# Two-layer trunk with differential, latent and gated delta-rule attention

A Trainium2 kernel in Tile, and a series of changes to it. Each change is traced through the code, then its result is given.

The kernel keeps activations transposed and runs its projections as three F32R matmuls of high and low parts, which `split` prepares on the scalar and vector engines. Layer 0 normalises the input, builds rotary tables and runs a pooling branch beside differential attention. Layer 1 runs latent attention from `mla_qkv` and a gated delta-rule scan in `gdn_half`, both multiplied by gates that `gate_proj` stores in DRAM scratch. Generators interleave these phases through `step`, and tagged tiles in SBUF pools and eight PSUM banks (`BANKS`) pass data between engines. Tile derives waits from the tiles' reads and writes and from slot reuse.

## The inputs

The reference program's inputs, by name, type and shape:

~~~text
x: float32 [1, 1024, 1024]
p: float32 [2, 1, 1024, 256]
positions: int32 [1, 1024]
norm_g: float32 [2, 1024]
ple_w_gate: float32 [2, 1024, 1024]
ple_w_proj: float32 [2, 256, 1024]
ev_w_in: float32 [1, 1024, 3584]
ev_pool_w: float32 [1, 4, 64, 64]
ev_pool_scale: float32 [1, 256]
ev_q_norm: float32 [1, 64]
ev_k_norm: float32 [1, 64]
ev_lambda: float32 [1, 4, 64]
ev_subln: float32 [1, 128]
ev_w_out: float32 [1, 1024, 1024]
od_w_in: float32 [1, 1024, 3016]
od_q_a_norm: float32 [1, 256]
od_w_uq: float32 [1, 256, 768]
od_kv_a_norm: float32 [1, 128]
od_w_ukv: float32 [1, 128, 1024]
od_q_norm: float32 [1, 192]
od_k_norm: float32 [1, 192]
od_conv_w: float32 [1, 4, 1536]
od_a_log: float32 [1, 4]
od_dt_bias: float32 [1, 4]
od_o_norm: float32 [1, 128]
od_w_out: float32 [1, 1024, 1024]
~~~

## The kernel

This version passes the check below. Parts that the changes do not touch are left out, as marked.

~~~python
import math
from contextlib import ExitStack
import numpy as np
import concourse.bass as bass
import concourse.tile as tile
from concourse import mybir
from concourse._compat import with_exitstack
F32 = mybir.dt.float32
F32R = mybir.dt.float32r
I32 = mybir.dt.int32
AF = mybir.ActivationFunctionType
ALU = mybir.AluOpType
AX = mybir.AxisListType
PSUM = bass.MemoryType.PSUM
DRAM = bass.MemoryType.DRAM
EPS = 1e-6
NEG = -1e30
P = 128
T_ = 1024
D = 1024
NT = T_ // P
KC = D // P
C_ID, C_MASK, C_ONE, C_LE, C_GT, C_INVF, C_ICNT, C_IW = 0, 128, 640, 768, 896, 1024, 1064, 1096
C_END = 1098
LAM_INIT = 0.8 - 0.6 * math.exp(0.0)
BANKS = dict(acc=2, s=2, tr=1, o=1, x=2)
WINDOWS = (2, 4, 8, 16)
ROOT = (8.0 / 3) ** 4
def constant_table():
# ... lines 30 to 37 left out
    f32 = np.power(np.float32(10000.0), -np.arange(32, dtype=np.float32) * np.float32(2.0 / 64))
    c[:, C_INVF:C_INVF + 40] = np.concatenate([f8, f32])[None, :]
    for b in range(2):
        for p in range(P):
            w = WINDOWS[2 * b + p // 64]
            c[p, C_ICNT + 16 * b:C_ICNT + 16 * b + 16] = 1.0 / np.minimum(np.arange(16) + 1, w)
            c[p, C_IW + b] = 1.0 / w
    return c
@with_exitstack
def trunk_kernel(ctx, tc, a, out, layers=2):
    nc = tc.nc
    v, s, g, pe, dma = nc.vector, nc.scalar, nc.gpsimd, nc.tensor, nc.sync
    cp = ctx.enter_context(tc.tile_pool(name="const", bufs=1))
    wp = ctx.enter_context(tc.tile_pool(name="weights", bufs=9))
    pp = ctx.enter_context(tc.tile_pool(name="psum", bufs=2, space=PSUM))
    dp = ctx.enter_context(tc.tile_pool(name="scratch", bufs=1, space=DRAM))
    uid = [0]
    pools = {}
    def nm(p):
        uid[0] += 1
        return f"{p}{uid[0]}"
    def open_pool(name, side="left"):
        st = ExitStack()
        p = st.enter_context(tc.tile_pool(name=name, bufs=1, side=side, reuse_waits="tile"))
        return st, p
    def T(tag, bufs, shape=(512,), dt=F32, pool=None, parts=P):
        return (pool or pools["y"]).tile([parts, *shape], dt, tag=tag, bufs=bufs, name=nm(tag))
    def S(tag, n, bufs=4):
        return pools["sm"].tile([P, n], F32, tag="s_" + tag, bufs=bufs, name=nm(tag))
    def bank(tag):
        return pp.tile([P, 512], F32, tag=tag, bufs=BANKS[tag], name=nm(tag))
    def xt():
        return T("x", 32, dt=F32R, pool=pools["x"])
    cst = cp.tile([P, C_END], F32, name="cst")
    ident = cst[:, C_ID:C_ID + P]
    ones = cst[:, C_ONE:C_ONE + P]
    LE, GT = cst[:, C_LE:C_LE + P], cst[:, C_GT:C_GT + P]
    def vec(pool, name, ap, n):
        t = pool.tile([P, n], F32, name=name)
        dma.dma_start(t, ap)
        return t
    def row(pool, name, ap, n):
        t = pool.tile([P, n], F32, name=name)
        dma.dma_start(t, ap.partition_broadcast(P))
        return t
    def rsqrt(x, n, tag):
# ... lines 84 to 90 left out
        return y
    def mean_rsqrt(ss, n, width, tag):
        m = S(tag + "m", n, 2)
        v.tensor_scalar(m, ss, ROOT / width, ROOT * EPS, ALU.mult, ALU.add)
        return rsqrt(m, n, tag)
    def copy(i, out_, in_):
        if i % 2 == 0:
            s.copy(out_, in_)
        else:
            v.tensor_copy(out_, in_)
    def split(hi, lo, src, scale=None):
        if scale is None:
            s.copy(hi, src)
            v.tensor_tensor(out=lo, in0=src, in1=hi.bitcast(F32), op=ALU.subtract)
        else:
            s.activation(hi, src, AF.Identity, scale=scale)
            v.scalar_tensor_tensor(out=lo, in0=src, scalar=scale, in1=hi.bitcast(F32),
                                   op0=ALU.mult, op1=ALU.subtract)
    def mm3(ps, lh, ll, rh, rl, first, last):
        pe.matmul(ps, lh, rh, start=first, stop=False)
        pe.matmul(ps, lh, rl, start=False, stop=False)
        pe.matmul(ps, ll, rh, start=False, stop=last)
    def stage(src):
        raw = wp.tile([P, 512], F32, tag="raw", bufs=4, name=nm("raw"))
        dma.dma_start(raw, src)
        return raw
    def wload(ap, c0, n, nk=KC, row=0):
        res = []
        for k in range(row, row + nk):
            raw = wp.tile([P, 512], F32, tag="raw", bufs=4, name=nm("raw"))[:, :n]
            hi = wp.tile([P, 512], F32R, tag="hi", name=nm("wh"))[:, :n]
            lo = wp.tile([P, 512], F32R, tag="lo", name=nm("wl"))[:, :n]
            dma.dma_start(raw, ap[k * P:(k + 1) * P, c0:c0 + n])
            split(hi, lo, raw)
            res.append((hi, lo))
        return res
    def proj_tok(act, w, t, n, ps):
        h, c = divmod(t, 4)
        sl = slice(c * P, c * P + P)
        for k in range(len(w)):
            xh, xl = act[k][h]
            mm3(ps[:, :n], xh[:, sl], xl[:, sl], w[k][0][:, :n], w[k][1][:, :n], k == 0, k == len(w) - 1)
    def proj_T(act, w, j, h, ps, order=None):
        sl = slice(j * P, j * P + P)
        ks = order or list(range(len(w)))
        for i, k in enumerate(ks):
            xh, xl = act[k][h]
            mm3(ps, w[k][0][:, sl], w[k][1][:, sl], xh, xl, i == 0, i == len(ks) - 1)
    def token_rstd(sums):
        ps = bank("o")
        for c in range(4):
            pe.matmul(ps[:, c:c + 1], sums[:, c * P:(c + 1) * P], ones[:, 0:1], start=True, stop=True)
        return mean_rsqrt(ps[:, 0:4], 4, D, "tok")
    def token_row(dst, cols, dg):
# ... lines 145 to 148 left out
        s.copy(dst, ps)
    def rope_tables(pool, lo, n, tmp, tab=None):
        ct, st = [(tab or pool.tile)([P, NT, 2 * n], F32, name=nm(i)) for i in ("cos", "sin")]
        acc = st.rearrange("p t n -> p (t n)")[:, 0:NT * n]
        fr = ct.rearrange("p t n -> p (t n)")[:, 0:NT * n]
        ang, part, ti = tmp(F32), tmp(F32), tmp(I32)
        for t in range(NT):
            v.tensor_scalar(ang[:, t * n:(t + 1) * n], cst[:, C_INVF + lo:C_INVF + lo + n], posf[:, t:t + 1], None, ALU.mult)
        for i in range(3):
            if i < 2:
                v.tensor_scalar(part.bitcast(I32), ang.bitcast(I32), -65536, None, ALU.bitwise_and)
                v.tensor_tensor(out=ang, in0=ang, in1=part, op=ALU.subtract)
                src = part
            else:
                src = ang
            for c, cj in enumerate(TURN_PARTS):
                v.tensor_scalar(ti, src, cj, None, ALU.mult)
                v.scalar_tensor_tensor(out=fr, in0=src, scalar=cj, in1=ti, op0=ALU.mult, op1=ALU.subtract)
                if i == 0 and c == 0:
                    v.tensor_copy(acc, fr)
                else:
                    v.tensor_tensor(out=acc, in0=acc, in1=fr, op=ALU.add)
        tab = []
        for shift, t in ((0.0, ang), (0.25, part)):
            v.tensor_scalar(t, acc, shift, None, ALU.add)
            v.tensor_copy(ti, t)
            v.tensor_tensor(out=t, in0=t, in1=ti, op=ALU.subtract)
            v.tensor_scalar(t, t, 0.4999999, -0.4999999, ALU.min, ALU.max)
            s.activation(t, t, AF.Sin, scale=2.0 * math.pi)
            tab.append(t.rearrange("p (t f) -> p t f", f=n))
        for half in range(2):
            g.tensor_copy(ct[:, :, half * n:(half + 1) * n], tab[1])
        g.tensor_scalar(st[:, :, 0:n], tab[0], -1.0, None, ALU.mult)
        g.tensor_copy(st[:, :, n:2 * n], tab[0])
        return ct, st
    def rope(eng, x, tmp, ct, st, groups, n):
        nt = x.shape[1]
        def tb(t, lo, hi):
            return t[:, :, lo:hi].unsqueeze(2).to_broadcast([P, nt, groups, hi - lo])
# ... lines 188 to 190 left out
        eng.tensor_tensor(out=x, in0=x, in1=tmp, op=ALU.add)
    def softmax_rows(mms, w, scale, m):
        pm = T(f"p{m}", PBUFS[m], (PW[0],))
        prev = -NEG
# ... lines 195 to 206 left out
        return pm, sums
    def attend(pm, nblk, vals, ps, banks=("tr",)):
        def product(c, pt):
            for blk in range(4 * c, min(4 * c + 4, nblk)):
                pe.matmul(ps, pt[:, (blk % 4) * P:(blk % 4 + 1) * P], vals(blk), start=blk == 0, stop=blk == nblk - 1)
# ... lines 212 to 223 left out
    def scratch(n):
        return [[dp.tile([P, 512], F32, name=f"{n}_{k}_{h}") for h in range(2)] for k in range(KC)]
# ... lines 226 to 228 left out
    rstd = [cp.tile([P, NT], F32, name=f"rstd{i}") for i in range(2)]
    hrstd = [cp.tile([P, NT], F32, name=f"hrstd{i}") for i in range(2)]
    def set_rstd(layer, h, r):
        v.tensor_copy(rstd[layer][:, 4 * h:4 * h + 4], r)
        v.tensor_scalar(hrstd[layer][:, 4 * h:4 * h + 4], r, 0.5, None, ALU.mult)
# ... lines 234 to 236 left out
    PW, PBUFS = [T_ + 16], {0: 2, 1: 1}
# ... lines 238 to 243 left out
    npos = cp.tile([P, 48], F32, name="npos")
# ... lines 245 to 252 left out
    def load_x(h, k, sums):
        raw = slots[h][k]
        dma.dma_start(raw, a["xT"][k * P:(k + 1) * P, h * 512:(h + 1) * 512])
        hi, lo = xt(), xt()
        split(hi, lo, raw, ng[:, k:k + 1])
        hn[k][h] = (hi, lo)
        if k == 0:
            s.activation(sums, raw, AF.Square)
        else:
            sq = T("z", 2)
            s.activation(sq, raw, AF.Square)
            v.tensor_tensor(out=sums, in0=sums, in1=sq, op=ALU.add)
    def finish_x(h, sums):
        set_rstd(0, h, token_rstd(sums))
        token_row(rrow[h], rstd[0][:, 4 * h:4 * h + 4], T("sq", 3))
    L = T_ + 16
# ... lines 269 to 271 left out
    def pool_in(ps, j, h):
        if j < 2:
            v.tensor_tensor(out=px[j][:, 16 + 512 * h:528 + 512 * h], in0=ps, in1=rrow[h], op=ALU.mult)
            return
        ag, th = pg[2 * (j - 2) + h], T("z", 2)
        v.tensor_tensor(out=ag, in0=ps, in1=rrow[h], op=ALU.mult)
        s.activation(th, ag, AF.Tanh, scale=0.5)
        v.scalar_tensor_tensor(out=ag, in0=th, scalar=1.0, in1=ag, op0=ALU.add, op1=ALU.mult)
    sums = [T("o", 2) for _ in range(2)]
    first, w_pool = [bank(n) for n in ("acc", "acc", "s", "s")], []
    for k in range(KC):
        load_x(0, k, sums[0])
        w_pool += wload(a["ev_w_in"], 0, 512, row=k, nk=1)
        for j in range(4):
            q = slice(j * P, j * P + P)
            mm3(first[j], w_pool[k][0][:, q], w_pool[k][1][:, q], *hn[k][0], k == 0, k == KC - 1)
    second = [bank(n) for n in ("x", "x", "tr")]
    dma.dma_start(cst[:, P:C_END], a["cst"][:, P:C_END])
    for k in range(KC):
        load_x(1, k, sums[1])
        for j in range(3):
            q = slice(j * P, j * P + P)
            mm3(second[j], w_pool[k][0][:, q], w_pool[k][1][:, q], *hn[k][1], k == 0, k == KC - 1)
        if k == 2:
            finish_x(0, sums[0])
        if k > 3:
            pool_in(first[k - 4], k - 4, 0)
    finish_x(1, sums[1])
    second.append(bank("acc"))
    proj_T(hn, w_pool, 3, 1, second[3])
    for j in range(4):
        pool_in(second[j], j, 1)
    rtmp = T("g", 3, (3, 64))
    rtmp = [rtmp[:, i, :] for i in range(3)]
    cos0, sin0 = rope_tables(yp, 0, 8, lambda dt: rtmp.pop().bitcast(dt),
                             lambda shape, dt, name: T("pt", 2, shape[1:], dt))
    lvt = T("o", 2)[:, 0:256]
    dma.dma_start(lvt, a["ev_lambda"].rearrange("o a b -> (o a b)").partition_broadcast(P))
    neglam = yp.tile([P, 1], F32, name="neglam")
    ld, le = S("ld", 2), S("le", 2)
    for i in range(2):
        v.tensor_tensor_reduce(out=lvt[:, 128 * i:128 * i + 64], in0=lvt[:, 128 * i:128 * i + 64],
                               in1=lvt[:, 128 * i + 64:128 * i + 128], scale=1.0, scalar=0.0,
                               op0=ALU.mult, op1=ALU.add, accum_out=ld[:, i:i + 1])
    s.activation(le, ld, AF.Exp)
    v.scalar_tensor_tensor(out=neglam, in0=le[:, 1:2], scalar=-LAM_INIT, in1=le[:, 0:1], op0=ALU.add, op1=ALU.subtract)
    grow = yp.tile([P, 2, 16], F32, name="grow")
    gcol = yp.tile([P, 2], F32, name="gcol")
    v.memset(gcol, 1.0)
    cosq, sinq = [[yp.tile([P, NT, 16], F32, name=nm(n)) for _ in range(2)] for n in ("cosq", "sinq")]
    for j, n in enumerate(("ev_q_norm", "ev_k_norm")):
        dma.dma_start(grow[:, j, :], a[n].rearrange("o d -> (o d)")[0:16].partition_broadcast(P))
        for lo in (0, 64):
# ... lines 325 to 334 left out
    pw = yp.tile([P, 2, P], F32, name="pw")
# ... lines 336 to 341 left out
        def shift_add(dst, src, sh, lo):
            g.tensor_tensor(out=dst[lo:P, sh:L], in0=src[lo:P, sh:L], in1=src[lo:P, 0:L - sh], op=ALU.add)
            g.memset(dst[lo:P, 0:sh], 0.0)
# ... lines 345 to 361 left out
    def even_proj(hd, st):
# ... lines 363 to 394 left out
        def transposes(h):
            Q, K = T("Q", 3, (4, 512), F32R), T("K", 4, (2, 512), F32R)
# ... lines 397 to 425 left out
    def even_attn(hd, st):
        o, ss, fac, prob = [None] * 2, [None] * 2, {}, {}
        def scores(i):
            h, c = divmod(i, 4)
            if c == 0:
                o[h], ss[h] = T("o", 2), S("oss", 4)
            w = (i + 1) * P
            qs = slice(c * P, c * P + P)
            pr = []
            for m in range(2):
                def mms(cc, n, ps, m=m):
                    q, k = st["Q"][h], st["K"][cc]
                    pe.matmul(ps[:, 0:n], q[:, m, qs], k[:, m, 0:n], start=True, stop=False)
                    pe.matmul(ps[:, 0:n], q[:, 2 + m, qs], k[:, m, 0:n], start=False, stop=True)
                pr.append(softmax_rows(mms, w, 0.125, m))
            (p0, s0), (p1, s1) = pr
            r0, r1, cc = S("r0", 1), S("r1", 1), S("cc", 1)
            v.reciprocal(r1, s1)
            v.reciprocal(r0, s0)
            v.tensor_scalar(cc, r1, s0, neglam, ALU.mult, ALU.mult)
            v.scalar_tensor_tensor(out=p0[:, 0:w], in0=p1[:, 0:w], scalar=cc, in1=p0[:, 0:w], op0=ALU.mult, op1=ALU.add)
            fac[i], prob[i] = r0, p0
        def values(i):
# ... lines 449 to 451 left out
            attend(prob[i], i + 1, lambda blk: st["V"][blk // 4][:, (blk % 4) * P:(blk % 4 + 1) * P], po, ("tr", "x"))
            s.activation(o[h][:, qs], po, AF.Identity, scale=fac[i])
            s.activation(T("th", 2, (P,)), o[h][:, qs], AF.Square, accum_out=ss[h][:, c:c + 1])
            if c < 3:
                return
            r = mean_rsqrt(ss[h], 4, 128, "on")
            v.tensor_tensor(out=r, in0=r, in1=hrstd[0][:, 4 * h:4 * h + 4], op=ALU.mult)
            for c in range(4):
                qs = slice(c * P, c * P + P)
                v.scalar_tensor_tensor(out=o[h][:, qs], in0=o[h][:, qs], scalar=r[:, c:c + 1], in1=st["G"][h][:, qs],
                                       op0=ALU.mult, op1=ALU.mult)
        def finish(h):
            tr = bank("tr")
            for c in range(4):
                qs = slice(c * P, c * P + P)
                pe.transpose(tr[:, qs], o[h][:, qs], ident)
            ct = T("sq", 3)
            s.activation(ct, tr, AF.Identity, scale=subln)
            dma.dma_start(cat[0][2 + hd][h], ct)
        for i in range(NT):
            scores(i)
            if i:
                values(i - 1)
            if i == 6:
                finish(0)
            yield
        values(NT - 1)
        yield
        finish(1)
        yield
    def ple_proj(layer, slot, outs):
        pT = [[None, None] for _ in range(2)]
        for h in range(2):
            for k in range(2):
                hi, lo = slot(), slot()
                split(hi, lo, stage(a["pT"][layer, k * P:(k + 1) * P, h * 512:(h + 1) * 512]))
                pT[k][h] = (hi, lo)
        yield
        for gq in range(2):
            w = wload(a["ple_w_proj"][layer], 512 * gq, 512, nk=2)
            for j in range(4):
                for h in range(2):
                    ps, t = bank("acc"), outs()
                    proj_T(pT, w, j, h, ps)
                    copy(h * (1 - layer), t, ps)
                    dma.dma_start(ple[layer][4 * gq + j][h], t)
                yield
    def fresh():
        return dict(Q=[], K=[], V=[], G=[])
    def step(*gens):
        for it in gens:
            next(it, None)
    st = fresh()
# ... lines 505 to 522 left out
    ystack.close()
    def out_stage(layer, w_out, res, nxt, beside=None):
        stk, pools["y"] = open_pool(f"out{layer}")
        pools["sm"] = pools["y"] if layer == 0 else gp
        ca = [[None, None] for _ in range(KC)]
        order = [0, 1, 2, 3, 4, 5, 6, 7] if layer == 0 else [4, 5, 6, 7, 0, 1, 2, 3]
        def load_cat(h):
            for k in order:
                hi, lo = xt(), xt()
                split(hi, lo, stage(cat[layer][k][h]))
                ca[k][h] = (hi, lo)
# ... lines 534 to 585 left out
    def dram_blocks(ap):
        return [[ap[k * P:(k + 1) * P, h * 512:(h + 1) * 512] for h in range(2)] for k in range(KC)]
# ... lines 588 to 590 left out
    def tables():
        tab1.extend(rope_tables(gp, 8, 32, lambda dt: T("u" if dt == I32 else "th", 2, dt=dt)[:, 0:256]))
# ... lines 593 to 598 left out
    H = 4
# ... lines 600 to 604 left out
    def dscr(n, shape=(512,)):
        return dp.tile([P, *shape], F32, name=n)
# ... lines 607 to 609 left out
    xinv = dscr("xinv", (1024,))
    def c3(t):
        return t.rearrange("p (c d) -> p c d", c=4)
    def bc(cols):
        return cols.unsqueeze(2).to_broadcast([P, 4, P])
    latg = ip.tile([P, 384], F32, name="latg")
    dma.dma_start(latg[:, 0:256], a["od_q_a_norm"].rearrange("o d -> (o d)").partition_broadcast(P))
    dma.dma_start(latg[:, 256:384], a["od_kv_a_norm"].rearrange("o d -> (o d)").partition_broadcast(P))
    kr = ip.tile([P, NT, 64], F32, name="kr")
    sskr = ip.tile([P, NT], F32, name="sskr")
    dba = ip.tile([P, NT, 8], F32, name="dba")
    gq = row(ip, "gq", a["od_q_norm"].rearrange("o d -> (o d)"), 192)
    gk = row(ip, "gk", a["od_k_norm"].rearrange("o d -> (o d)"), 192)
    cw = ip.tile([P, 12, 4], F32, name="cw")
# ... lines 624 to 628 left out
    rrow1 = [ip.tile([P, 512], F32, name=f"rrow1_{h}") for h in range(2)]
    la = [[None, None] for _ in range(3)]
    def latent(w, h):
# ... lines 632 to 634 left out
        for c in range(4):
# ... lines 636 to 655 left out
            for k in range(3):
                hi, lo = la[k][h]
                split(hi[:, cc], lo[:, cc], tr[:, k * P:(k + 1) * P])
        token_row(rrow1[h], rstd[1][:, 4 * h:4 * h + 4], T("nx", 2, (1024,), pool=bp)[:, 0:512])
    def latent_weights():
        his = [T(n, 3, dt=F32R) for n in ("cq", "ck", "cv") for _ in range(2)]
        los = [T("sp", 4, dt=F32R) for _ in range(4)] + [T("nx", 2, (1024,), F32R, pool=bp) for _ in range(2)]
        res = []
        for hp in range(2):
            for ap, k, c0, n in ((a["od_w_uq"], 0, 384 * hp, 384), (a["od_w_uq"], 1, 384 * hp, 384), (a["od_w_ukv"], 0, 512 * hp, 512)):
                raw = wp.tile([P, 512], F32, tag="raw", bufs=4, name=nm("raw"))[:, :n]
                dma.dma_start(raw, ap[k * P:(k + 1) * P, c0:c0 + n])
                hi, lo = his[len(res)][:, 0:n], los[len(res)][:, 0:n]
                split(hi, lo, raw)
                res.append((hi, lo))
        return [(res[0:2], res[2:3]), (res[3:5], res[5:6])]
    def mla_qkv(we, h):
        for c in range(4):
            t = 4 * h + c
            for hp in range(2):
                wq, wk = we[hp]
                pq, pk = bank("s"), bank("x")
                proj_tok(la[0:2], wq, t, 384, pq)
                proj_tok(la[2:3], wk, t, 512, pk)
                ss, sq = S("qss", 4), T("sqj", 1, (192,))
                for j in range(2):
                    s.activation(sq, pq[:, 192 * j:192 * j + 192], AF.Square, accum_out=ss[:, j:j + 1])
                    s.activation(sq[:, 0:P], pk[:, P * j:P * j + P], AF.Square, accum_out=ss[:, 2 + j:3 + j])
                v.tensor_scalar(ss[:, 2:4], ss[:, 2:4], sskr[:, t:t + 1], None, ALU.add)
                r = mean_rsqrt(ss, 4, 192, "mla")
                zz = T("zz", 2, (2, 512))
                for j in range(2):
                    v.scalar_tensor_tensor(out=zz[:, j, 128:320], in0=pq[:, 192 * j:192 * j + 192], scalar=r[:, j:j + 1], in1=gq,
                                           op0=ALU.mult, op1=ALU.mult)
                    v.scalar_tensor_tensor(out=zz[:, j, 0:128], in0=pk[:, P * j:P * j + P], scalar=r[:, 2 + j:3 + j],
                                           in1=gk[:, 0:P], op0=ALU.mult, op1=ALU.mult)
                s.copy(zz[:, :, 384:512], pk[:, 256:512].rearrange("p (j d) -> p j d", j=2))
                x, rt = zz[:, :, 256:320], T("rt", 2, (2, 64))
                def tb(tab, lo, hi):
                    return tab[:, t:t + 1, lo:hi].to_broadcast([P, 2, hi - lo])
                g.tensor_tensor(out=rt[:, :, 0:32], in0=x[:, :, 32:64], in1=tb(sin1, 0, 32), op=ALU.mult)
                g.tensor_tensor(out=rt[:, :, 32:64], in0=x[:, :, 0:32], in1=tb(sin1, 32, 64), op=ALU.mult)
                g.tensor_tensor(out=x, in0=x, in1=tb(cos1, 0, 64), op=ALU.mult)
                g.tensor_tensor(out=x, in0=x, in1=rt, op=ALU.add)
                g.tensor_tensor(out=zz[:, :, 320:384], in0=kr[:, t:t + 1, :].to_broadcast([P, 2, 64]),
                                in1=r[:, 2:4].unsqueeze(2).to_broadcast([P, 2, 64]), op=ALU.mult)
                dma.dma_start(qkv[h][:, c, 2 * hp:2 * hp + 2, :], zz)
                yield
    beta, gd = gp.tile([P, H, NT], F32, name="beta"), gp.tile([P, H, NT], F32, name="gd")
    egc, egr, egl = [gp.tile([P, H * NT], F32, name=n) for n in ("egc", "egr", "egl")]
    qscale = gp.tile([P, H * NT], F32, name="qscale")
    def decay():
        db = dba[:, :, 0:4].rearrange("p t h -> p h t")
        da = dba[:, :, 4:8].rearrange("p t h -> p h t")
        xs, e, den, s2, ser = [ip.tile([P, H, NT], F32, name=f"g_{n}") for n in ("x", "e", "den", "s2", "ser")]
        s.activation(beta, db, AF.Tanh, scale=0.5)
        v.tensor_scalar(beta, beta, 0.5, 0.5, ALU.mult, ALU.add)
        v.tensor_tensor(out=xs, in0=da, in1=dtb.unsqueeze(2).to_broadcast([P, H, NT]), op=ALU.add)
        v.tensor_scalar(e, xs, -1.0, None, ALU.mult)
        v.tensor_tensor(out=e, in0=e, in1=xs, op=ALU.min)
        s.activation(e, e, AF.Exp)
        v.tensor_scalar(den, e, 2.0, None, ALU.add)
        v.reciprocal(den, den)
        v.tensor_tensor(out=e, in0=e, in1=den, op=ALU.mult)
        v.tensor_tensor(out=s2, in0=e, in1=e, op=ALU.mult)
        v.memset(ser, 1.0 / 19)
        for n in range(17, 0, -2):
            v.tensor_tensor(out=ser, in0=ser, in1=s2, op=ALU.mult)
            v.tensor_scalar(ser, ser, 1.0 / n, None, ALU.add)
        v.scalar_tensor_tensor(out=ser, in0=ser, scalar=2.0, in1=e, op0=ALU.mult, op1=ALU.mult)
        v.scalar_tensor_tensor(out=ser, in0=xs, scalar=0.0, in1=ser, op0=ALU.max, op1=ALU.add)
        ea = S("ea", 4)
        s.activation(ea, alog, AF.Exp)
        v.tensor_scalar(ea, ea, -1.0, None, ALU.mult)
        v.tensor_tensor(out=gd, in0=ser, in1=ea.unsqueeze(2).to_broadcast([P, H, NT]), op=ALU.mult)
        for m, dst in ((LE, egc), (GT, egr), (ones, egl)):
            ps = bank("o")
            pe.matmul(ps[:, 0:32], m, gd.rearrange("p h t -> p (h t)"), start=True, stop=True)
            s.activation(dst, ps[:, 0:32], AF.Exp)
    def conv_half(w, zps, outs, hd, h):
        for j in range(3):
            b = 3 * hd + j
            if h == 0:
                zps.append(T("z4", 3, (T_ + 4,)))
                g.memset(zps[j][:, 0:3], 0.0)
            zp = zps[j]
            ps = bank("acc")
            proj_T(hn1, w, j, h, ps)
            v.tensor_tensor(out=zp[:, 3 + 512 * h:515 + 512 * h], in0=ps, in1=rrow1[h], op=ALU.mult)
            o, th = T(("cq", "ck", "cv")[j], 3), T("gz", 2, pool=bp)
            s.activation(o, zp[:, 512 * h:512 * h + 512], AF.Identity, scale=cw[:, b, 0:1])
            for tap in range(1, 4):
                v.scalar_tensor_tensor(out=o, in0=zp[:, 512 * h + tap:512 * h + tap + 512], scalar=cw[:, b, tap:tap + 1],
                                       in1=o, op0=ALU.mult, op1=ALU.add)
            s.activation(th, o, AF.Tanh, scale=0.5)
            v.scalar_tensor_tensor(out=o, in0=th, scalar=1.0, in1=o, op0=ALU.add, op1=ALU.mult)
            outs.append(o)
            if j == 0:
                dma.dma_start(gsc["q"][hd][h], o)
            yield
    def gate_proj(i):
        w = wload(w_in, 456 + 1536 + 512 * i, 512)
        for t in range(NT):
            ps = bank("acc")
            proj_tok(hn1, w, t, 512, ps)
            th, z = T("gz", 2, pool=bp), wp.tile([P, 512], F32, tag="raw", bufs=4, name=nm("gate"))
            s.activation(th, ps, AF.Tanh, scale=hrstd[1][:, t:t + 1])
            s.activation(z, ps, AF.Identity, scale=hrstd[1][:, t:t + 1])
            v.scalar_tensor_tensor(out=th, in0=th, scalar=1.0, in1=z, op0=ALU.add, op1=ALU.mult)
            dma.dma_start(gates[i][t // 4][:, t % 4, :], th)
            yield
    def gdn_prep(hd, h, q, k, vT):
        cs = slice(hd * NT + 4 * h, hd * NT + 4 * h + 4)
        bh = beta[:, hd, 4 * h:4 * h + 4]
        kt, qt, m = bank("x"), bank("x"), S("gm", 8)
        for i, (dst, src) in enumerate(((kt, k), (qt, q))):
            for c in range(4):
                pe.transpose(dst[:, c * P:(c + 1) * P], src[:, c * P:(c + 1) * P], ident)
            for c in range(4):
                s.activation(T("sqj", 1, (192,))[:, 0:P], dst[:, c * P:(c + 1) * P], AF.Square, accum_out=m[:, 4 * i + c:4 * i + c + 1])
        gg = T("w4", 3, (T_,))
        gs, ge = gg[:, 0:512], gg[:, 512:1024]
        g.tensor_tensor(out=c3(gs), in0=GT.unsqueeze(1).to_broadcast([P, 4, P]), in1=bc(gd[:, hd, 4 * h:4 * h + 4]), op=ALU.mult)
        ps = bank("x")
        for c in range(4):
            pe.matmul(ps[:, c * P:(c + 1) * P], gs[:, c * P:(c + 1) * P], LE, start=True, stop=True)
        s.activation(ge, ps, AF.Exp)
        for dst, cmp in ((gs, ALU.is_gt), (ge, ALU.is_ge)):
            g.affine_select(out=c3(dst), in_=c3(ge), pattern=[[0, 4], [1, P]], compare_op=cmp, fill=0.0, base=0,
                            channel_multiplier=-1)
        v.tensor_scalar(m, m, ROOT, 4 * ROOT * EPS, ALU.mult, ALU.add)
        r = rsqrt(m, 8, "gdn")
        rk = r[:, 0:4]
        w0, w2, hn_ = [S(n, 4) for n in ("gw0", "gw2", "ghn")]
        v.tensor_tensor(out=w0, in0=rk, in1=rk, op=ALU.mult)
        v.tensor_tensor(out=w0, in0=w0, in1=bh, op=ALU.mult)
        v.tensor_tensor(out=w2, in0=w0, in1=egr[:, cs], op=ALU.mult)
        v.scalar_tensor_tensor(out=hn_, in0=m[:, 0:4], scalar=0.5 / ROOT, in1=rk, op0=ALU.mult, op1=ALU.mult)
        v.tensor_scalar(qscale[:, cs], r[:, 4:8], 128.0 ** -0.5, None, ALU.mult)
        yield
        kw, kd, vb, QK, L = [T("sp", 4) for _ in range(5)]
        for dst, col, n in ((kw, egc[:, cs], "kw"), (kd, w2, "kd")):
            v.tensor_tensor(out=c3(dst), in0=c3(kt), in1=bc(col), op=ALU.mult)
            dma.dma_start(gsc[n][hd][h], dst)
        tr = bank("x")
        for c in range(4):
            pe.transpose(tr[:, c * P:(c + 1) * P], vT[:, c * P:(c + 1) * P], ident)
        v.tensor_tensor(out=c3(vb), in0=c3(tr), in1=bc(hn_), op=ALU.mult)
        dma.dma_start(gsc["vb"][hd][h], vb)
        yield
        for n, dst, mul, gam in (("L", L, k, gs), ("QK", QK, q, ge)):
            ps = bank("x")
            for c in range(4):
                cc = slice(c * P, c * P + P)
                pe.matmul(ps[:, cc], k[:, cc], mul[:, cc], start=True, stop=True)
            for c in range(4):
                cc = slice(c * P, c * P + P)
                v.scalar_tensor_tensor(out=dst[:, cc], in0=ps[:, cc], scalar=w0[:, c:c + 1], in1=gam[:, cc],
                                       op0=ALU.mult, op1=ALU.mult)
            dma.dma_start(gsc[n][hd][h], dst)
        block_load(nt, hd, h)
        yield
    def block_rows(hd, h, b):
        p = 16 * (2 * hd + h) + 4 * b
        return slice(p, p + 4)
    def block_load(N, hd, h):
        for b in range(4):
            q = slice(32 * b, 32 * b + 32)
            dma.dma_start(N[block_rows(hd, h, b)].rearrange("c (j i) -> c j i", j=32),
                          c3(gsc["L"][hd][h])[q, :, q].rearrange("j c i -> c j i"))
    def block_solve(nt):
        xf = T("nx", 2, (1024,), pool=bp)
        N, X = [t.rearrange("p (j i) -> p j i", j=32) for t in (nt, xf)]
        tm = T("tm", 1, (256,), pool=bp)
        g.memset(xf, 0.0)
        g.memset(xf[:, 0:1024:33], 1.0)
        for j in range(31):
            nr, ncol = j + 1, 31 - j
            t = tm[:, 0:nr * ncol].rearrange("p (a i) -> p a i", a=nr)
            v.tensor_tensor(out=t, in0=X[:, 0:nr, j:j + 1].to_broadcast([P, nr, ncol]),
                            in1=N[:, j:j + 1, j + 1:32].to_broadcast([P, nr, ncol]), op=ALU.mult)
            v.tensor_tensor(out=X[:, 0:nr, j + 1:32], in0=X[:, 0:nr, j + 1:32], in1=t, op=ALU.subtract)
        dma.dma_start(xinv, xf)
    def G(tag, bufs, shape=(512,)):
        return T(tag, bufs, shape, pool=pools["scan"])
    def gdn_solve(hd, h):
        L, U = G("L", 2), G("U", 2)
# ... lines 843 to 851 left out
        wk = G("wk", 2, (768,))
        UT3 = c3(wk[0:64, 0:256])
        UB = c3(wk[64:96, 0:128])
        W, W2 = wk[:, 256:384], wk[:, 512:768]
        g.memset(wk[0:64, 0:256], 0.0)
        for c in range(4):
            v.transpose(UT3[0:32, c, 0:32], U3[0:32, c, 0:32])
            v.transpose(UT3[32:64, c, 32:64], U3[32:64, c, 32:64])
            v.transpose(UB[:, c, :], U3[64:96, c, 64:96])
        ps = bank("acc")
        for c in range(4):
            ws = slice(32 * c, 32 * c + 32)
            pe.matmul(ps[32:64, ws], L3[0:32, c, 32:64], UT3[0:32, c, 0:32], start=True, stop=True)
            pe.matmul(ps[96:128, ws], L3[64:96, c, 96:128], UB[:, c, :], start=True, stop=True)
        s.copy(W[32:64], ps[32:64, 0:P])
        s.copy(W[96:128], ps[96:128, 0:P])
        px = bank("acc")
        for c in range(4):
            ws = slice(32 * c, 32 * c + 32)
            pe.matmul(px[0:32, ws], W[32:64, ws], U3[32:64, c, 32:64], start=True, stop=True)
            pe.matmul(px[64:96, ws], W[96:128, ws], U3[96:128, c, 96:128], start=True, stop=True)
            pe.matmul(px[32:64, ws], U3[32:64, c, 32:64], W[32:64, ws], start=True, stop=True)
        px3 = px[:, 0:P].rearrange("p (c d) -> p c d", c=4)
        for dst, src in ((UT3[32:64, :, 0:32], px3[32:64]), (U3[0:32, :, 32:64], px3[0:32]), (U3[64:96, :, 96:128], px3[64:96])):
            s.activation(dst, src, AF.Identity, scale=-1.0)
        ps = bank("acc")
        for c in range(4):
            pe.matmul(ps[64:128, 64 * c:64 * c + 64], L3[0:64, c, 64:128], UT3[:, c, :], start=True, stop=True)
        s.copy(W2[64:128], ps[64:128, 0:256])
        px = bank("acc")
        for c in range(4):
            ws = slice(64 * c, 64 * c + 64)
            pe.matmul(px[0:64, ws], W2[64:128, ws], U3[64:128, c, 64:128], start=True, stop=True)
        s.activation(U3[0:64, :, 64:128], c3(px[0:64, 0:256]), AF.Identity, scale=-1.0)
        for t, is_l in ((vb, False), (kw, True)):
# ... lines 887 to 902 left out
    def gdn_half(pair, h, st):
        for hd in pair:
            st[hd] = (*st[hd], G("od", 2))
        for c in range(4):
            yield
            cc = slice(c * P, c * P + P)
            for hd in pair:
# ... lines 910 to 916 left out
                else:
# ... lines 918 to 920 left out
                    v.tensor_tensor(out=vn, in0=vb[:, cc], in1=p1[:, 0:P], op=ALU.subtract)
                    s.activation(t1, p1[:, P:2 * P], AF.Identity, scale=egc[:, n:n + 1])
                pe.matmul(p2[:, P:2 * P], kd[:, cc], vn, start=True, stop=True)
                pe.matmul(p2[:, 0:P], QK[:, cc], vn, start=True, stop=True)
                S2 = G(f"S{hd % 2}", 2, (P,))
                if Sm is None:
                    v.tensor_copy(S2, p2[:, P:2 * P])
                    s.copy(od[:, cc], p2[:, 0:P])
                else:
                    v.scalar_tensor_tensor(out=S2, in0=Sm, scalar=egl[:, n:n + 1], in1=p2[:, P:2 * P], op0=ALU.mult, op1=ALU.add)
                    v.tensor_tensor(out=od[:, cc], in0=t1, in1=p2[:, 0:P], op=ALU.add)
                state[hd] = S2
        yield
        for hd in pair:
            od = st[hd][-1]
            qs = qscale[:, hd * NT + 4 * h:hd * NT + 4 * h + 4]
            gt_ = G("gt", 2)
            dma.dma_start(c3(gt_), gates[1][h][:, :, hd * P:(hd + 1) * P])
            ss, m = S("sss", 4), S("sm", 4)
            for c in range(4):
                cc = slice(c * P, c * P + P)
                s.activation(G("t1", 2, (P,)), od[:, cc], AF.Square, accum_out=ss[:, c:c + 1])
            v.tensor_tensor(out=m, in0=qs, in1=qs, op=ALU.mult)
            v.tensor_tensor(out=m, in0=m, in1=ss, op=ALU.mult)
            r = mean_rsqrt(m, 4, 128, "sn")
            v.tensor_tensor(out=r, in0=r, in1=qs, op=ALU.mult)
            tr = bank("x")
            for c in range(4):
                cc = slice(c * P, c * P + P)
                v.scalar_tensor_tensor(out=od[:, cc], in0=od[:, cc], scalar=r[:, c:c + 1], in1=gt_[:, cc], op0=ALU.mult, op1=ALU.mult)
                pe.transpose(tr[:, cc], od[:, cc], ident)
            ct = G("ct", 2)
            s.activation(ct, tr, AF.Identity, scale=onorm)
            dma.dma_start(cat[1][4 + hd][h], ct)
    def mla_prep(hd, st, banks=("acc",)):
        nb = 0
        for h in range(2):
            z = T("z", 1, (4, 384), pool=mp)
            Q, K, V = T("Q", 3, (3, 512), F32R, mp), T("K", 3, (4, 512), F32R, mp), T("V", 4, pool=mp)
            for n, t in (("Q", Q), ("K", K), ("V", V)):
                st[n].append(t)
            dma.dma_start(z, qkv[h][:, :, hd, 0:384])
            dma.dma_start(c3(V), qkv[h][:, :, hd, 384:512])
            yield
            rot = [wp.tile([P, 512], F32R, tag=n, name=nm("rot")) for n in ("hi", "lo")]
            for lo, hi_, lo_ in ((2 * P, *rot), (0, K[:, 2], K[:, 3]), (P, Q[:, 1], Q[:, 2])):
                ps = bank(banks[nb % len(banks)])
                nb += 1
                for c in range(4):
                    pe.transpose(ps[:, c * P:(c + 1) * P], z[:, c, lo:lo + P], ident)
                split(hi_, lo_, ps)
            for i, t in enumerate(rot):
                dma.dma_start(Q[64 * i:64 * i + 64, 0].bitcast(F32), t[0:64].bitcast(F32))
                for q in (slice(0, 64), slice(64, P)):
                    dma.dma_start(K[q, i].bitcast(F32), t[64:128].bitcast(F32))
            yield
    def mla_attn(hd, st):
        gate, og, fac, prob = [None] * 2, [None] * 2, {}, {}
        def scores(i):
            h, c = divmod(i, 4)
            if c == 0:
                gate[h], og[h] = T("gt", 2), T("og", 2)
                dma.dma_start(c3(gate[h]), gates[0][h][:, :, hd * P:(hd + 1) * P])
            qs = slice(c * P, c * P + P)
            def mms(cc, n, ps):
                q, k = st["Q"][h], st["K"][cc]
                pe.matmul(ps[:, 0:n], q[:, 1, qs], k[:, 2, 0:n], start=True, stop=False)
                pe.matmul(ps[:, 0:n], q[:, 1, qs], k[:, 3, 0:n], start=False, stop=False)
                pe.matmul(ps[:, 0:n], q[:, 2, qs], k[:, 2, 0:n], start=False, stop=False)
                pe.matmul(ps[:, 0:n], q[:, 0, qs], k[:, 0, 0:n], start=False, stop=False)
                pe.matmul(ps[:, 0:n], q[:, 0, qs], k[:, 1, 0:n], start=False, stop=True)
            pm, s0 = softmax_rows(mms, (i + 1) * P, 192.0 ** -0.5, i % 2)
            r0 = S("r0", 1)
            v.reciprocal(r0, s0)
            fac[i], prob[i] = r0, pm
        def values(i):
            h, c = divmod(i, 4)
            qs = slice(c * P, c * P + P)
            po = bank("o")[:, 0:P]
            attend(prob[i], i + 1, lambda blk: st["V"][blk // 4][:, (blk % 4) * P:(blk % 4 + 1) * P], po,
                   ("tr", "x") if hd == H - 1 else ("tr",))
            v.scalar_tensor_tensor(out=og[h][:, qs], in0=po, scalar=fac[i], in1=gate[h][:, qs], op0=ALU.mult, op1=ALU.mult)
            if c < 3:
                return
            tr = bank("tr")
            for c in range(4):
                qs = slice(c * P, c * P + P)
                pe.transpose(tr[:, qs], og[h][:, qs], ident)
            ct = T("ct", 1)
            s.copy(ct, tr)
            dma.dma_start(cat[1][hd][h], ct)
        for i in range(NT):
            scores(i)
            if i:
                values(i - 1)
            yield
        values(NT - 1)
        yield
    w = wload(w_in, 0, 456)
    for h in range(2):
        latent(w, h)
    krt = T("gz", 2, pool=bp).rearrange("p (t o d) -> p t o d", o=1, d=64)
    rope(g, kr.unsqueeze(2), krt, cos1, sin1, 1, 32)
    decay()
    we = latent_weights()
    def both():
        for h in range(2):
            yield from mla_qkv(we, h)
    qkvs, gp0, gp1 = both(), gate_proj(0), gate_proj(1)
    for _ in range(NT):
        step(qkvs, gp0, qkvs)
    step(gp0)
    nt = T("nx", 2, (1024,), pool=bp)
    prep = iter(())
    for hd in range(H):
        w, zps = wload(w_in, 456 + 384 * hd, 384), []
        for h in range(2):
            outs = []
            cv = conv_half(w, zps, outs, hd, h)
            step(cv, prep, cv, prep, cv, prep, prep)
            prep = gdn_prep(hd, h, *outs)
    step(gp1, prep, gp1, prep, gp1, prep, prep)
    istack.close()
    istack, mp = open_pool("mla")
    fstack, fp = open_pool("embed")
    fill = ple_proj(1, lambda: T("pT", 8, dt=F32R, pool=fp), lambda: wp.tile([P, 512], F32, tag="raw", bufs=4, name=nm("ple")))
    step(fill)
    block_solve(nt)
    PW[0], PBUFS[1] = T_, 1
    PBUFS[0] = 2
    st = dict(Q=[], K=[], V=[])
    ahead = mla_prep(0, st, ("s", "x"))
# ... lines 1053 to 1056 left out
    def gdn():
        parts = [(pair, h, {}) for pair in ((0, 1), (2, 3)) for h in range(2)]
        yield from gdn_load(*parts[0])
        for n, part in enumerate(parts):
            ahead = gdn_load(*parts[n + 1]) if n < 3 else iter(())
            for i, _ in enumerate(gdn_half(*part)):
                if i in (1, 3):
                    step(ahead)
                yield
        sstack.close()
# ... lines 1067 to 1099 left out
TURN_PARTS = _turn_parts()
# ... lines 1101 to 1128 left out
def kernel(**inputs):
# ... lines 1130 to 1134 left out
    for name, arr in layout(inputs).items():
        arrays[f"in_{name}"] = arr
        args[name] = nc.dram_tensor(f"in_{name}", arr.shape, mybir.dt.from_np(arr.dtype), kind="ExternalInput").ap()
    out = nc.dram_tensor("out_T", (D, T_), F32, kind="ExternalOutput").ap()
# ... lines 1139 to 1143 left out
~~~

## The check

Each version is built for the chip and then run in the instruction-level simulator with its race detector on. The run must end, and the outputs must be finite and agree with the reference within bounds. A version can fail by a data race (a PSUM bank conflict among them), a semaphore race, a deadlock, NaN or inf, wrong values, a read of memory that it has not written, or a refusal by the build. The simulator fills memory that was never written with NaN and refuses most reads of bytes that still belong to an earlier tile. Tile gives a tile its slot at its first write; tiles of one tag take their slots in the order in which the code first writes them, while other ready work may be reordered; a deadlock over slots is found when the kernel is built.

## Change 1, to the kernel above

~~~diff
--- before.py
+++ after.py
@@ -936,14 +936,15 @@
             qs = qscale[:, hd * NT + 4 * h:hd * NT + 4 * h + 4]
             gt_ = G("gt", 2)
             dma.dma_start(c3(gt_), gates[1][h][:, :, hd * P:(hd + 1) * P])
+            sq = G("ct", 2)
+            s.activation(sq, od, AF.Square)
             ss, m = S("sss", 4), S("sm", 4)
-            for c in range(4):
-                cc = slice(c * P, c * P + P)
-                s.activation(G("t1", 2, (P,)), od[:, cc], AF.Square, accum_out=ss[:, c:c + 1])
+            v.tensor_reduce(out=ss, in_=c3(sq), axis=AX.X, op=ALU.add)
             v.tensor_tensor(out=m, in0=qs, in1=qs, op=ALU.mult)
             v.tensor_tensor(out=m, in0=m, in1=ss, op=ALU.mult)
             r = mean_rsqrt(m, 4, 128, "sn")
             v.tensor_tensor(out=r, in0=r, in1=qs, op=ALU.mult)
+            v.tensor_tensor(out=r, in0=r, in1=hrstd[1][:, 4 * h:4 * h + 4], op=ALU.mult)
             tr = bank("x")
             for c in range(4):
                 cc = slice(c * P, c * P + P)
~~~

The change replaces the four accumulating squares in `gdn_half` with one `AF.Square` into a tile of tag `ct` and a vector reduction, and multiplies `r` by `hrstd[1]`. Two things are to be checked: whether the per-token factor `hrstd[1]` enters the product of `od`, `r` and `gt_` exactly once, and whether the two slots of `ct` serve `sq` and the output `ct` in turn.

`gate_proj` forms `th` as the tanh of `ps` times `hrstd[1][:, t:t + 1]` and `z` as `ps` times the same column, then stores `th` plus one, times `z`. `set_rstd` makes `hrstd` half of the token's reciprocal deviation, so the stored block is already the whole gate of the normalised projection. `gdn_half` loads it into `gt_`, where block c belongs to token block 4h + c. The added line multiplies column c of `r` by column 4h + c of `hrstd[1]`, and the product of `od`, `r` and `gt_` then holds that factor twice.

Per head, `sq` and then `ct` are written under tag `ct`. `sq` is read by `v.tensor_reduce`, and the output tile by the store to `cat[1][4 + hd][h]`, so two slots alternate without conflict. `c3(sq)` gives four sums over 128 columns, the sums that `ss` held before.

After the transposes `onorm` scales by feature, not by token. Each token of these four heads leaves scaled by an extra `hrstd[1]`, finite and wrong.

Verdict: it gives wrong values.

Result: the version gave wrong values.

~~~text
output 0 (1, 1024, 1024): relative error 3.752e-01 (under 2e-2 is asked for); farthest at (0, 790, 666): -7.336765289306641 for -69.92122650146484
~~~

## Change 2, to the kernel above

~~~diff
--- before.py
+++ after.py
@@ -672,17 +672,21 @@
     def mla_qkv(we, h):
         for c in range(4):
             t = 4 * h + c
+            ss, sq, pqk = S("qss", 8), T("sqj", 1, (192,)), []
             for hp in range(2):
                 wq, wk = we[hp]
-                pq, pk = bank("s"), bank("x")
+                pq, pk = [bank(n) for n in (("s", "x"), ("s", "x"), ("tr", "o"))[(2 * t + hp) % 3]]
+                pqk.append((pq, pk))
                 proj_tok(la[0:2], wq, t, 384, pq)
                 proj_tok(la[2:3], wk, t, 512, pk)
-                ss, sq = S("qss", 4), T("sqj", 1, (192,))
                 for j in range(2):
-                    s.activation(sq, pq[:, 192 * j:192 * j + 192], AF.Square, accum_out=ss[:, j:j + 1])
-                    s.activation(sq[:, 0:P], pk[:, P * j:P * j + P], AF.Square, accum_out=ss[:, 2 + j:3 + j])
-                v.tensor_scalar(ss[:, 2:4], ss[:, 2:4], sskr[:, t:t + 1], None, ALU.add)
-                r = mean_rsqrt(ss, 4, 192, "mla")
+                    n = 4 * hp + j
+                    s.activation(sq, pq[:, 192 * j:192 * j + 192], AF.Square, accum_out=ss[:, n:n + 1])
+                    s.activation(sq[:, 0:P], pk[:, P * j:P * j + P], AF.Square, accum_out=ss[:, n + 2:n + 3])
+                v.tensor_scalar(ss[:, 4 * hp + 2:4 * hp + 4], ss[:, 4 * hp + 2:4 * hp + 4], sskr[:, t:t + 1], None, ALU.add)
+            rr = mean_rsqrt(ss, 8, 192, "mla")
+            for hp in range(2):
+                (pq, pk), r = pqk[hp], rr[:, 4 * hp:4 * hp + 4]
                 zz = T("zz", 2, (2, 512))
                 for j in range(2):
                     v.scalar_tensor_tensor(out=zz[:, j, 128:320], in0=pq[:, 192 * j:192 * j + 192], scalar=r[:, j:j + 1], in1=gq,
@@ -704,6 +708,9 @@
     beta, gd = gp.tile([P, H, NT], F32, name="beta"), gp.tile([P, H, NT], F32, name="gd")
     egc, egr, egl = [gp.tile([P, H * NT], F32, name=n) for n in ("egc", "egr", "egl")]
     qscale = gp.tile([P, H * NT], F32, name="qscale")
+    gdp = [gp.tile([P, H, NT], F32R, name=n) for n in ("gdh", "gdl")]
+    GTr = ip.tile([P, P], F32R, name="GTr")
+    s.copy(GTr, GT)
     def decay():
         db = dba[:, :, 0:4].rearrange("p t h -> p h t")
         da = dba[:, :, 4:8].rearrange("p t h -> p h t")
~~~

The change makes `mla_qkv` project both head pairs before one shared `mean_rsqrt`, rotates their banks, and adds the tiles `gdp` and `GTr`. Two things are to be checked: whether `s`, `x`, `tr` and `o` have enough banks for both pairs to stay live until their last reads, and whether the columns of `ss` match the slices of `rr` used for each pair.

The index `(2 * t + hp) % 3` selects `s` and `x` for 0 and 1, and `tr` and `o` for 2. One `t` uses two consecutive indices, so its pairs are 0 and 1, 2 and 0, or 1 and 2. That is never more than two `s`, two `x`, one `tr` and one `o`, which is what `BANKS` holds. `gate_proj`, stepped in between, draws on `acc`. When `t` is 1, its first pair goes to `tr` and `o`, and its second reuses the banks of the first pair of `t` 0. The last readers of those banks, the products into `zz` and the `s.copy` from `pk[:, 256:512]`, stand earlier in the code and need nothing from the later `t`.

For pair `hp` the query sums go to columns 4hp and 4hp + 1 of `ss`, and the key sums to 4hp + 2 and 4hp + 3, where `sskr` is added. `rr` has the same eight columns. With `r` cut at 4hp to 4hp + 4, `r[:, j]` scales queries, while `r[:, 2 + j]` and `r[:, 2:4]` scale keys. The `gdp` tiles are neither written nor read in this version, and `GTr` is written once and not read.

Verdict: it passes the check.

Result: the version passed the check.

## Change 3, on top of change 2

~~~diff
--- before.py
+++ after.py
@@ -47,6 +47,7 @@
 def trunk_kernel(ctx, tc, a, out, layers=2):
     nc = tc.nc
     v, s, g, pe, dma = nc.vector, nc.scalar, nc.gpsimd, nc.tensor, nc.sync
+    put = nc.scalar
     cp = ctx.enter_context(tc.tile_pool(name="const", bufs=1))
     wp = ctx.enter_context(tc.tile_pool(name="weights", bufs=9))
     pp = ctx.enter_context(tc.tile_pool(name="psum", bufs=2, space=PSUM))
@@ -467,7 +468,7 @@
                 pe.transpose(tr[:, qs], o[h][:, qs], ident)
             ct = T("sq", 3)
             s.activation(ct, tr, AF.Identity, scale=subln)
-            dma.dma_start(cat[0][2 + hd][h], ct)
+            put.dma_start(cat[0][2 + hd][h], ct)
         for i in range(NT):
             scores(i)
             if i:
@@ -480,22 +481,29 @@
         finish(1)
         yield
     def ple_proj(layer, slot, outs):
-        pT = [[None, None] for _ in range(2)]
-        for h in range(2):
+        def half(h):
+            res = []
             for k in range(2):
                 hi, lo = slot(), slot()
                 split(hi, lo, stage(a["pT"][layer, k * P:(k + 1) * P, h * 512:(h + 1) * 512]))
-                pT[k][h] = (hi, lo)
-        yield
-        for gq in range(2):
-            w = wload(a["ple_w_proj"][layer], 512 * gq, 512, nk=2)
-            for j in range(4):
-                for h in range(2):
-                    ps, t = bank("acc"), outs()
-                    proj_T(pT, w, j, h, ps)
-                    copy(h * (1 - layer), t, ps)
-                    dma.dma_start(ple[layer][4 * gq + j][h], t)
-                yield
+                res.append(((hi, lo),) * 2)
+            return res
+        pT = half(0)
+        w = []
+        yield
+        for h in range(2):
+            for j in range(8):
+                if h == 0 and j % 4 == 0:
+                    w.append(wload(a["ple_w_proj"][layer], 128 * j, 512, nk=2))
+                if h == 0 and j == 4:
+                    nxt = half(1)
+                ps, t = bank("acc"), outs()
+                proj_T(pT, w[j // 4], j % 4, h, ps)
+                s.copy(t, ps)
+                put.dma_start(ple[layer][j][h], t)
+                if j % 2:
+                    yield
+            pT = nxt
     def fresh():
         return dict(Q=[], K=[], V=[], G=[])
     def step(*gens):
@@ -739,6 +747,7 @@
             ps = bank("o")
             pe.matmul(ps[:, 0:32], m, gd.rearrange("p h t -> p (h t)"), start=True, stop=True)
             s.activation(dst, ps[:, 0:32], AF.Exp)
+        split(*gdp, gd)
     def conv_half(w, zps, outs, hd, h):
         for j in range(3):
             b = 3 * hd + j
@@ -780,12 +789,14 @@
                 pe.transpose(dst[:, c * P:(c + 1) * P], src[:, c * P:(c + 1) * P], ident)
             for c in range(4):
                 s.activation(T("sqj", 1, (192,))[:, 0:P], dst[:, c * P:(c + 1) * P], AF.Square, accum_out=m[:, 4 * i + c:4 * i + c + 1])
+        gg, ps = T("w4", 3, (T_,), F32R), bank("x")
+        for i, part in enumerate(gdp):
+            gi = gg[:, 512 * i:512 * i + 512]
+            g.tensor_tensor(out=c3(gi), in0=LE.unsqueeze(1).to_broadcast([P, 4, P]),
+                            in1=bc(part[:, hd, 4 * h:4 * h + 4].bitcast(F32)), op=ALU.mult)
+            pe.matmul(ps, GTr, gi, start=i == 0, stop=i == 1)
         gg = T("w4", 3, (T_,))
         gs, ge = gg[:, 0:512], gg[:, 512:1024]
-        g.tensor_tensor(out=c3(gs), in0=GT.unsqueeze(1).to_broadcast([P, 4, P]), in1=bc(gd[:, hd, 4 * h:4 * h + 4]), op=ALU.mult)
-        ps = bank("x")
-        for c in range(4):
-            pe.matmul(ps[:, c * P:(c + 1) * P], gs[:, c * P:(c + 1) * P], LE, start=True, stop=True)
         s.activation(ge, ps, AF.Exp)
         for dst, cmp in ((gs, ALU.is_gt), (ge, ALU.is_ge)):
             g.affine_select(out=c3(dst), in_=c3(ge), pattern=[[0, 4], [1, P]], compare_op=cmp, fill=0.0, base=0,
@@ -958,7 +969,7 @@
                 pe.transpose(tr[:, cc], od[:, cc], ident)
             ct = G("ct", 2)
             s.activation(ct, tr, AF.Identity, scale=onorm)
-            dma.dma_start(cat[1][4 + hd][h], ct)
+            put.dma_start(cat[1][4 + hd][h], ct)
     def mla_prep(hd, st, banks=("acc",)):
         nb = 0
         for h in range(2):
@@ -969,7 +980,7 @@
             dma.dma_start(z, qkv[h][:, :, hd, 0:384])
             dma.dma_start(c3(V), qkv[h][:, :, hd, 384:512])
             yield
-            rot = [wp.tile([P, 512], F32R, tag=n, name=nm("rot")) for n in ("hi", "lo")]
+            rot = [T("rot", 2, dt=F32R, pool=mp) for _ in range(2)]
             for lo, hi_, lo_ in ((2 * P, *rot), (0, K[:, 2], K[:, 3]), (P, Q[:, 1], Q[:, 2])):
                 ps = bank(banks[nb % len(banks)])
                 nb += 1
@@ -1015,7 +1026,7 @@
                 pe.transpose(tr[:, qs], og[h][:, qs], ident)
             ct = T("ct", 1)
             s.copy(ct, tr)
-            dma.dma_start(cat[1][hd][h], ct)
+            put.dma_start(cat[1][hd][h], ct)
         for i in range(NT):
             scores(i)
             if i:
@@ -1050,7 +1061,7 @@
     istack.close()
     istack, mp = open_pool("mla")
     fstack, fp = open_pool("embed")
-    fill = ple_proj(1, lambda: T("pT", 8, dt=F32R, pool=fp), lambda: wp.tile([P, 512], F32, tag="raw", bufs=4, name=nm("ple")))
+    fill = ple_proj(1, lambda: T("pT", 6, dt=F32R, pool=fp), lambda: wp.tile([P, 512], F32, tag="raw", bufs=4, name=nm("ple")))
     step(fill)
     block_solve(nt)
     PW[0], PBUFS[1] = T_, 1
~~~

The change moves several stores to the scalar queue, reorders `ple_proj` by halves with six `pT` slots, moves `rot` to its own tag, and forms the decay matmul from `GTr` and `gdp`. Two things are to be checked: whether `half(1)` can obtain its `pT` slots while `half(0)` is still read, and whether the new matmul gives the same exponents in `ps`.

`half(0)` takes four `pT` tiles out of six slots in layer 1. At `j == 4`, `half(1)` wants four more: its first pair fills the two free slots, and its second needs slots whose last readers are the matmuls of `j` 7. Those matmuls need `w[1]`, loaded above `half(1)`, and `acc` banks, which `s.copy(t, ps)` empties into `raw` tiles. `w[0]` and `w[1]` together take four of the nine slots of `hi` and of `lo`, tags that `rot` no longer uses. The waiting split holds one of four `raw` slots; three remain for `t`, freed by `put.dma_start`. None of this needs `half(1)`, and Tile may run the ready copies first, so the slots come free before the reads of `h` 1. In layer 0 the version it starts from already held eight such tiles at once.

The old matmul summed the product of `GT`, `gd` and `LE` over partitions with `gd` multiplied into `GT`; now `gd` is multiplied into `LE`. `split(*gdp, gd)` in `decay` makes the low part `gd` minus the high part, and the two matmuls accumulate over 512 columns, one bank by the Trainium skill's PSUM page. `GTr` copies `GT`, so `ps` receives the same exponents up to the rounding of the low part.

Verdict: it passes the check.

Result: the version passed the check.

## Change 4, to the kernel above

~~~diff
--- before.py
+++ after.py
@@ -758,10 +758,9 @@
         for t in range(NT):
             ps = bank("acc")
             proj_tok(hn1, w, t, 512, ps)
-            th, z = T("gz", 2, pool=bp), wp.tile([P, 512], F32, tag="raw", bufs=4, name=nm("gate"))
+            th = T("gz", 2, pool=bp)
             s.activation(th, ps, AF.Tanh, scale=hrstd[1][:, t:t + 1])
-            s.activation(z, ps, AF.Identity, scale=hrstd[1][:, t:t + 1])
-            v.scalar_tensor_tensor(out=th, in0=th, scalar=1.0, in1=z, op0=ALU.add, op1=ALU.mult)
+            v.scalar_tensor_tensor(out=th, in0=th, scalar=1.0, in1=ps, op0=ALU.add, op1=ALU.mult)
             dma.dma_start(gates[i][t // 4][:, t % 4, :], th)
             yield
     def gdn_prep(hd, h, q, k, vT):
@@ -863,8 +862,8 @@
             ws = slice(32 * c, 32 * c + 32)
             pe.matmul(ps[32:64, ws], L3[0:32, c, 32:64], UT3[0:32, c, 0:32], start=True, stop=True)
             pe.matmul(ps[96:128, ws], L3[64:96, c, 96:128], UB[:, c, :], start=True, stop=True)
-        s.copy(W[32:64], ps[32:64, 0:P])
-        s.copy(W[96:128], ps[96:128, 0:P])
+        v.tensor_copy(W[32:64], ps[32:64, 0:P])
+        v.tensor_copy(W[96:128], ps[96:128, 0:P])
         px = bank("acc")
         for c in range(4):
             ws = slice(32 * c, 32 * c + 32)
~~~

The change drops `z` from `gate_proj`, multiplying `th` plus one by `ps` directly, and moves two copies into `W` in `gdn_solve` to the vector engine. Two things are to be checked: whether the values stored in `gates` carry the per-token scale that `mla_attn` and `gdn_half` rely on, and whether both parts of `W` hold the finished products from `ps` before the next matmuls read them.

`proj_tok` leaves in `ps` the projection of `hn1` by the gate weights. In the kernel above, two activations read it with `scale=hrstd[1][:, t:t + 1]`: one gives the tanh, the other gives `z`, and the stored block is `th` plus one, times `z`. The change keeps the scale on the tanh but multiplies by `ps` itself. Each stored row is therefore the right gate divided by that token's `hrstd[1]`. `mla_attn` forms `og` as `po` times `fac[i]` times `gate[h]`, and `gdn_half` forms `od` times `r` times `gt_`. `fac[i]` is the reciprocal of a softmax sum, and `r` normalises `od`, so neither supplies the missing scale.

In `gdn_solve` four matmuls per part fill 32 columns each, 128 in all, of `ps[32:64]` and `ps[96:128]`. Both `v.tensor_copy` calls read these ranges after those matmuls and write fp32 into the same partitions of `W`. The matmuls into `px` read `W` afterwards, and Tile orders both dependencies, so this place holds.

The heads of both branches reach `cat[1]` finite, with a wrong factor that differs from token to token.

Verdict: it gives wrong values.

Result: the version gave wrong values.

~~~text
output 0 (1, 1024, 1024): relative error 2.519e+01 (under 2e-2 is asked for); farthest at (0, 987, 432): -4945.75830078125 for -23.492630004882812
~~~
